# A change to a kernel

A Trainium2 kernel in raw Bass. Each change is traced through the code before it is run; then its result is given, and at the end why.

## The inputs

From the reference program:

~~~python
D_MODEL = 1024
BATCH = 1
SEQ = 512
DEPTH = 2
HEAD_DIM = 64
N_HEADS_A = 8
N_HEADS_B = 8
N_KV_HEADS_B = 2
DILATED_BRANCHES = ((128, 1), (512, 4), (2048, 16))
WINDOW_B = 128
REL_BUCKETS = 32
REL_MAX_DIST = 1024
N_REL_HEADS = N_HEADS_A + N_HEADS_B
D_ATTN_IN = (3 * N_HEADS_A + N_HEADS_B + 2 * N_KV_HEADS_B) * HEAD_DIM
D_ATTN_OUT = (N_HEADS_A + N_HEADS_B) * HEAD_DIM
RWKV_HEAD = 64
RWKV_HEADS = D_MODEL // RWKV_HEAD
DECAY_LORA = 64
AAA_LORA = 64
GATE_LORA = 128
D_FF = 4 * D_MODEL
N_ATTN_LAYERS = (DEPTH + 1) // 2
N_RWKV_LAYERS = DEPTH // 2
NORM_EPS = 1e-6
GN_EPS = 64e-5
NEG_INF = -1e30
F32 = jnp.float32
DEPTH_2 = 1
PLE_DIM = 256
S5_WIDTH = 512
S5_GROUP = 16
S5_GROUPS = S5_WIDTH // S5_GROUP
S5_STATE = 64
S5_DT_MIN = 1e-3
S5_DT_MAX = 1e-1
LRU_WIDTH = 1280
LRU_HEADS = 10
LRU_HEAD_DIM = LRU_WIDTH // LRU_HEADS
LRU_C = 8.0
CONV_WIDTH = 4
IN_COLS = 2 * S5_WIDTH + 2 * LRU_WIDTH + 2 * D_MODEL
_drawn_inputs = setup_inputs
def setup_inputs(seed=0):
    out = dict(first_inputs(seed))
    for name, value in second_inputs(seed + 1).items():
        if name != "x":
            out[name + "_2"] = value
    return out
def setup_inputs(seed=0):
    import zlib
    import numpy as np
    out = dict(_drawn_inputs(seed))
    spreads = {}
    factors = {'attn_sink': 8.0,
     'rk_gn_b': 4.613,
     'rk_w1': 5.709,
     'rk_w2': 6.013,
     's5_a_re_2': 64.0,
     's5_a_im_2': 37.576,
     's5_log_dt_2': 45.056,
     's5_b_re_2': 52.864,
     's5_b_im_2': 54.632,
     's5_c_re_2': 52.768,
     's5_c_im_2': 51.952,
     'conv_b_2': 5.697,
     'lru_b_a_2': 44.761,
     'lru_b_x_2': 8.0,
     'g_post_2': 2.849}
    for name, (base, spread) in spreads.items():
        noise = np.random.default_rng([zlib.crc32(name.encode()), seed]).standard_normal(out[name].shape)
        drawn = base * np.exp(spread * noise) if base else spread * noise
        out[name] = __import__('jax').numpy.asarray(drawn.astype(out[name].dtype))
    for name, factor in factors.items():
        out[name] = (out[name] * factor).astype(out[name].dtype)
    return out
~~~

## The kernel

This version passes the check below. Parts that the changes do not touch are left out, as marked.

~~~python
from contextlib import ExitStack
import numpy as np
import concourse.bass as bass
from concourse import mybir
P = 128
SEQ = 512
D = 1024
DT = D // P
FF = 4 * D
FT = FF // P
HEAD = 64
NORM_EPS = 1e-6
# ... lines 13 to 15 left out
UPB = 8
RING = 4
AHEAD = 2
# ... lines 19 to 21 left out
LEVELS = 6
S5W, S5G, S5N = 512, 32, 64
ST = S5G * S5N // P
XT = S5W // P
LRUW = 1280
LT = LRUW // P
CONV = 4
PLE = 256
TWO_PI = 6.283185
PI_BELOW = 3.1415925
ROUND = 1.5 * 2.0 ** 23
ROUND12 = 1.5 * 2.0 ** 11
TURN_PARTS = [6.28125, 0.0019350051879882812, 3.01991598196e-07]
DECAY = float(np.exp(-0.5))
SINK_W = 3 * P + SEQ
SINK_AT = 4
PAD = SEQ + 2
LPAD = SEQ + CONV - 1
F32 = mybir.dt.float32
F32R = mybir.dt.float32r
ALU = mybir.AluOpType
ACT = mybir.ActivationFunctionType
AX = mybir.AxisListType
DENSE = [
    ("qk", 13, DT), ("v", 5, DT), ("attn_out", DT, DT),
    ("up0a", FT // 2, DT), ("down0a", DT, FT // 2), ("up0b", FT // 2, DT), ("down0b", DT, FT // 2),
    ("r", DT, DT), ("lora_w", 1, DT), ("k", DT, DT), ("lora_a", 1, DT), ("lora_g", 2, DT), ("rv", DT, DT), ("o", DT, DT),
    ("up1a", FT // 2, DT), ("down1a", DT, FT // 2), ("up1b", FT // 2, DT), ("down1b", DT, FT // 2),
    ("w_in", 2 * XT + 2 * LT + 2 * DT, DT), ("lru", 2 * LT, 1), ("glu", 2 * XT, XT), ("w_bs", DT, XT), ("w_bl", DT, LT), ("w_out", DT, DT), ("ple", DT, PLE // P), ("gate", DT, DT),
# ... lines 51 to 57 stand in the diff
    for name, n, k in DENSE:
        first_block[name], first_tile[name] = len(last_tile), tile
        units = n * k
        for b in range(-(-units // UPB)):
            last = min(units, (b + 1) * UPB) - 1
            if b < LED.get(name, 0) - 1:
                lead_count[len(last_tile)] = len(lead_count) + 1
            last_tile.append(tile + last // k + 1)
            split += name in SPLIT
            split_count.append(split)
        tile += n
    return first_block, first_tile, last_tile, split_count, lead_count
FIRST_BLOCK, FIRST_TILE, LAST_TILE, SPLIT_COUNT, LEAD_COUNT = plan()
SHAPE = {name: (n, k) for name, n, k in DENSE}
NBLOCKS = len(LAST_TILE)
IN_TILES = ([("s5x", x) for x in range(XT)] + [("lrux", x) for x in range(LT)] + [("gs", x) for x in range(DT)]
            + [("gl", x) for x in range(DT)] + [("s5g", x) for x in range(XT)] + [("lrug", x) for x in range(LT)])
IN_COLUMN = {"s5x": 0, "s5g": XT, "lrux": 2 * XT, "lrug": 2 * XT + LT, "gs": 2 * XT + 2 * LT, "gl": 2 * XT + 2 * LT + DT}
FOLDED = (2, 6)
JOINED = (3, 7)
# ... lines 78 to 83 stand in the diff
LOW_BY_VECTOR += [FIRST_BLOCK["gate"] + b for b in range(2)]
LOW_BY_VECTOR += [FIRST_BLOCK["r"] + b for b in range(2, DT)] + [FIRST_BLOCK["k"] + b for b in range(4)]
LOW_BY_VECTOR += [FIRST_BLOCK["w_in"] + b for b in range(2, 4)]
def normed_before(n):
    return DT * (n - sum(f < n for f in FOLDED))
def means_before(n):
    return sum(1 if f in FOLDED else 6 if f in JOINED else 0 if f - 1 in JOINED else 2 if f % 2 else DT for f in range(n))
def crossed_sum(x):
    return 4 * x - 2 if x else 1
def added_sums(x):
    return 4 * x + 1
def summed(n):
    return DT - 1 if n in FOLDED else crossed_sum(DT - 1) + 1 if n in JOINED else DT - 2 if n % 2 else 0
def sums_before(n):
    return sum(summed(f) for f in range(n))
BLOCKS = SEQ // P
GATED = 2 * DT + XT + LT
S5_PAIRS = ST // 2
def s5_in_after(p):
    return XT + 3 * p
def s5_out_after(p):
    return XT + 4 + 3 * p
COLS = {}
_at = 0
for _name, _n in [("norm_g", 8 * DT), ("mu_prev", 6 * DT), ("mu_next", 6 * DT), ("k_k", DT), ("k_a", DT),
                  ("r_k", DT), ("gn_w", DT), ("gn_b", DT), ("w0", 2 * DT), ("a0", 2 * DT), ("g_pre", DT),
                  ("g_post", DT), ("a_re", ST), ("a_im", ST), ("log_dt", ST), ("s5_d", XT),
                  ("conv_w", CONV * LT), ("conv_b", LT), ("b_a", LT), ("b_x", LT), ("lam", LT),
# ... lines 112 to 162 left out
def program(nc, t, out):
    ctx = ExitStack()
    with ctx:
# ... lines 166 to 175 left out
        ring_lo = rounded("ring_lo", ring, RING * BLOCK)
        ring_hi = ctx.enter_context(nc.sbuf_tensor("ring_hi", [P, RING * BLOCK], F32R))
        h = sb("h", DT * SEQ)
        u = sb("u", DT * PAD)
        u_lo = rounded("u_lo", u, DT * PAD)
        cols = sb("cols", NCOLS)
        consts = sb("consts", NCONST)
        sq = sb("sq", 2 * SEQ)
        spare = sb("spare", SEQ)
        small = sb("small", 64)
        der = sb("der", 6 * DT + DT + 8 * ST + 2 * LT)
        s5c = sb("s5c", ST * 2 * 32)
        arena = sb("arena", ARENA)
        ps = ctx.enter_context(nc.psum_tensor("ps", [P, 8 * SEQ], F32))
        lines_dram = nc.dram_tensor("bias_lines", [16, 2 * SEQ], F32)
        tables_dram = nc.dram_tensor("s5_tables", [ST, P, 2 * SEQ], F32)
        top = [0]
        def take(width):
            a = arena[:, top[0]:top[0] + width]
            top[0] += width
            assert top[0] <= ARENA, top[0]
            return a
        def take_rounded(name, width):
            take(width)
            return rounded(name, arena, width, top[0] - width)
        def take_parts(name, width):
            value, low = take(width), rounded(name + "_lo", arena, width, top[0] - width)
            return value, low, take_rounded(name + "_hi", width)
        def bank(b, width=SEQ):
            return ps[:, b * SEQ:b * SEQ + width]
        def out_bank(name, j):
            return bank(j if LEAD <= j < LED.get(name, 0) else (FIRST_TILE[name] + j) % 2)
        def tile(buf, i):
            return buf[:, bass.ts(i, SEQ)]
        def u_tile(i, shift=0):
            return u[:, bass.ds(i * PAD + 1 + shift, SEQ)]
        def u_lo_tile(i):
            return u_lo[:, bass.ds(i * PAD + 1, SEQ)]
        def col(name, i=0):
            return cols[:, bass.ds(COLS[name] + i, 1)]
        def const(name, i=0, width=P):
            return consts[:, CONSTS[name] + i * width:CONSTS[name] + (i + 1) * width]
        def square_tile(n, x):
            if n in FOLDED:
                return tile(wbuf, x)
            return u_tile(x) if n % 2 else sq[:, x % 2 * SEQ:(x % 2 + 1) * SEQ]
        def root(n):
            at = 32 if n in JOINED else 57 if n - 1 in JOINED else 48
            return small[:, at:at + BLOCKS]
        def root_inverse(n):
            at = 44 if n - 1 in JOINED else 52
            return small[:, at:at + BLOCKS]
        joined_square = small[:, 12:12 + BLOCKS]
        def spread_bank(n):
            return bank(7 if n - 1 in JOINED else 6)
        def joined_tile(c, x):
            return (u_tile(x), sq[:, min(x, 1) * SEQ:(min(x, 1) + 1) * SEQ], tile(by_gain, x))[c]
        def joined_mean(c):
            return bank(5)[:, (c - 1) * BLOCKS:c * BLOCKS] if c else bank(7)[:, 0:BLOCKS]
        def of_head(a, e):
            return a[e * HEAD:(e + 1) * HEAD, :]
        def chunks(a):
            return a.rearrange("p (c s) -> p c s", c=NCH)
# ... lines 239 to 251 left out
        wbuf = take(DT * SEQ)
# ... lines 253 to 260 left out
        pt_sb = [wbuf[:, n * SEQ:(n + 1) * SEQ] for n in range(4)]
# ... lines 262 to 269 left out
        tmp0 = bias0 + ST * 128
        top[0] = stage0
        mid, mid_lo, mid_hi = take_parts("mid", FT // 2 * SEQ)
        by_gain = take(DT * SEQ)
        mlp_u_hi = rounded("mlp_u_hi", arena, DT * SEQ, top[0] - DT * SEQ)
        relu = [take(SEQ) for _ in range(2)]
        turn_a, turn_b = [take(SEQ) for _ in range(2)], [take(SEQ) for _ in range(2)]
        turn_cs = [take(2 * SEQ) for _ in range(2)]
        top[0] = stage0
        rT = wbuf
        y_lo = rounded("y_lo", arena, DT * SEQ)
        k_mix_hi = rounded("k_mix_hi", arena, DT * SEQ, top[0])
        y_hi = rounded("y_hi", arena, DT * SEQ, top[0])
        kk = take(DT * SEQ)
        kTr = take(DT * SEQ)
        r_mix_hi = rounded("r_mix_hi", arena, DT * SEQ, top[0])
        vTr = take(DT * SEQ)
        lo_w, lo_a = take(SEQ), take(SEQ)
        lo_g = [take(SEQ) for _ in range(2)]
        lora2 = take(6 * P)
        pair0 = top[0]
        r_mix_lo = rounded("r_mix_lo", arena, DT * SEQ, top[0])
        k_mix_lo = rounded("k_mix_lo", arena, DT * SEQ, top[0] + DT * SEQ)
        mix_r, mix_k = [take(DT * SEQ) for _ in range(2)]
        mixes = [mix_r, kTr, mix_k, mix_r, vTr, mix_k]
        mix_parts = {0: (r_mix_hi, r_mix_lo), 2: (k_mix_hi, k_mix_lo)}
        top[0] = pair0
        ring_hi_values = rounded("ring_hi_values", ring_hi, RING * BLOCK, dtype=F32)
        of_u, of_ring, of_ring_hi = [[b[:, n * SEQ:(n + 1) * SEQ] for n in range(RING * BLOCK // SEQ)]
                                     for b in (u, ring, ring_hi_values)]
        over_mixes = [take(SEQ) for _ in range(2 * DT)]
        beside = [take(SEQ) for _ in range((ARENA - top[0]) // SEQ - 1)] + [spare[:, :]]
        FEATURES = ["al", "ro", "ka", "be", "kd", "g"]
        homes = [of_u + of_ring_hi[4:], of_ring_hi[0:4] + over_mixes[0:8]]
        feats = [[{name: home[6 * d + n] for n, name in enumerate(FEATURES)} for d in range(2)] for home in homes]
        R = [{"T": over_mixes[12 + d], "L": of_ring[4 + d], "X": of_ring[6 + d], "TT": of_ring[d]} for d in range(2)]
        o_sb, dev = beside[2:4], beside[4:6]
        joined = [arena[:, pair0 + (8 + 2 * d) * SEQ:pair0 + (10 + 2 * d) * SEQ].rearrange("p (n s) -> p n s", n=2)
                  for d in range(2)]
        for d in range(2):
            R[d]["Ma"], R[d]["alT"] = over_mixes[8 + 2 * d], over_mixes[9 + 2 * d]
            R[d]["M0"], R[d]["M1"] = [over_mixes[14:16], beside[0:2]][d]
            R[d]["Q"], R[d]["step"], R[d]["S"] = R[d]["Ma"], R[d]["alT"], R[d]["T"]
        v_u = [[sq[:, e * SEQ:(e + 1) * SEQ] for e in range(2)], of_ring[2:4]]
        p_end = [[take(NCH) for _ in range(2)] for _ in range(2)]
        def over_pairs(body):
            def of_pair(i):
                return (lambda per, c=0: i * per + c) if 0 <= i < DT else None
            for i in range(DT):
                body(i % 2, of_pair(i), of_pair(i - 1), of_pair(i + 1))
        def pair_tile(buf, n):
            return buf[:, bass.ds(n(SEQ), SEQ)]
        def pair_col(name, n, d=0):
            return cols[:, bass.ds(n(1, COLS[name] + d * DT), 1)]
        top[0] = stage0
        in_u_hi = rounded("in_u_hi", arena, DT * SEQ)
        s5x = take(XT * SEQ)
        gs_lo = rounded("gs_lo", arena, DT * SEQ, top[0])
        gs = take(DT * SEQ)
        gl = take(DT * SEQ)
        late = arena[:, top[0]:top[0] + DT * SEQ]
        lrux = take(LT * LPAD)
        take(-LT * LPAD % 8)
        s5_at = top[0]
# ... lines 334 to 347 left out
        rate = [tile(wbuf, n) for n in range(DT)] + [sq[:, n * SEQ:(n + 1) * SEQ] for n in range(2)]
# ... lines 349 to 373 left out
        y_ready, y_taken = sem("y_ready"), sem("y_taken")
# ... lines 375 to 377 left out
        def _(sp):
# ... lines 379 to 447 left out
            b0, t0 = FIRST_BLOCK["w_in"], FIRST_TILE["w_in"]
# ... lines 449 to 475 left out
        def _(pe):
            def dense(name, rhs, steps=1, rhs_ready=None, after=None, lead=None, midway=None):
# ... lines 478 to 480 left out
                wide = LED.get(name, 0)
                def product(i, j, x):
# ... lines 483 to 486 left out
                            pe.wait_ge(sem("weights_split"), i * (per * k // UPB) + SPLIT_COUNT[b])
# ... lines 488 to 493 left out
                    y = out_bank(name, j)
# ... lines 495 to 507 left out
                def step(i):
                    first = 0
                    if lead is not None:
                        first = wide or LEAD
                        for x in range(k):
                            lead(x)
                            for j in range(first):
                                if x == 0 and j < LEAD:
# ... lines 516 to 544 left out
            def mean_columns(squares, first, last, out=bank(7)):
                for b in range(BLOCKS):
                    mm = nc.tensor.matmul(out[:, b:b + 1], squares[:, b * P:(b + 1) * P], const("mean", 0, 1),
                                          start=first and b == 0, stop=last and b == BLOCKS - 1)
# ... lines 549 to 648 left out
                pe.wait_ge(sem("weights_split"), SPLIT_COUNT[b])
# ... lines 650 to 710 left out
            first, last = (lambda per, c=0: c), (lambda per, c=0: (DT - 1) * per + c)
# ... lines 712 to 750 left out
            def each_scored(d, F):
                for c in range(NCH):
                    for e in range(2):
                        rows, crossed, at = slice(e * HEAD, (e + 1) * HEAD), slice((1 - e) * HEAD, (2 - e) * HEAD), slice(c * CH, (c + 1) * CH)
                        chain = nc.tensor.matmul(B[d][crossed, at], F["al"][rows, at], F["be"][rows, at], start=True, stop=True)
                        if c == NCH - 1 and e == 1:
                            chain.then_inc(sem("scores_ready"), 1)
                        direct = nc.tensor.matmul(C[d][rows, at], F["ka"][rows, at], F["al"][rows, at], start=True, stop=True)
                direct.then_inc(sem("scores_ready"), 1)
            def each_turned_al(d, F, v=None):
                for c in range(NCH):
                    for e in range(2):
# ... lines 763 to 767 left out
                        mm = nc.tensor.matmul(A[d][crossed, at], F["al"][rows, at], const("eye", 0, CH)[rows, :], start=True, stop=True)
# ... lines 769 to 779 left out
            def each_stacked(outs, F, b, whole=True):
                for c in range(NCH):
                    at = slice(c * CH, (c + 1) * CH)
                    for name, crossed in (("ka", False), ("be", True)):
# ... lines 784 to 796 left out
            def out_variances(n):
                for d in range(2):
                    pe.wait_ge(sem("o_squared"), n(2, d + 1))
                    nc.tensor.matmul(O[d], const("head_sum"), dev[d], start=True, stop=True
                                     ).then_inc(sem("var_ready"), 1)
            def pair(parity, n, prev, nxt):
                F = feats[parity]
                def bonus_quarter(x, q):
# ... lines 805 to 808 left out
                    for e in range(2):
                        rows = slice(e * HEAD, (e + 1) * HEAD)
                        mm = nc.tensor.matmul(C[x][rows, at], const("head_sum")[rows, rows], F[x]["kd"][rows, at], start=True, stop=True)
                    if q == 3:
                        mm.then_inc(sem("bonus_ready"), 1)
                if prev:
                    pe.wait_ge(sem("bonus_done"), prev(2, 2))
# ... lines 816 to 825 left out
                for l in range(1, LEVELS):
# ... lines 827 to 839 left out
                    for d in range(2):
# ... lines 841 to 854 left out
                        if prev and l == 1 and d == 1:
                            pe.wait_ge(sem("v_turned"), n(1, 1))
                            out_variances(prev)
                        if l == 3:
# ... lines 859 to 866 left out
                            each_stacked([C[d], O[d]], F[d], F[d]["ro"]).then_inc(sem("scores_ready"), 1)
# ... lines 868 to 878 left out
                def states_added(d):
                    for j in range(NCH - 1):
                        _, at = of_step(j, d)
                        for e in range(2):
                            mm = nc.tensor.matmul(B[d][e * HEAD:(e + 1) * HEAD, at], F[d][("ka", "be")[e]][:, at], v_u[d][e][:, at],
# ... lines 884 to 891 left out
                def state_outputs(j, d):
                    _, at = of_step(j, d)
                    for e in range(2):
                        rows = slice(e * HEAD, (e + 1) * HEAD)
                        mm = nc.tensor.matmul(O[d][rows, at], R[d]["S"][rows, at], F[d]["ro"][rows, at],
# ... lines 897 to 906 left out
                def step_matrices(d):
                    for j in range(1, NCH - 1):
                        _, at = of_step(j, d)
                        for e in range(2):
                            rows, crossed = slice(e * HEAD, (e + 1) * HEAD), slice((1 - e) * HEAD, (2 - e) * HEAD)
                            mm = nc.tensor.matmul(C[d][rows, at], R[d]["Q"][crossed, at], F[d][("ka", "be")[e]][crossed, at],
# ... lines 913 to 933 left out
                states_added(1)
                if nxt:
                    pe.wait_ge(sem("z_taken"), nxt(6, 6))
                for d in range(2):
                    own_outputs(d)
                for j in range(1, NCH):
                    for d in range(2):
                        _, at = of_step(j, d)
                        pe.wait_ge(sem("state_ready"), n(14, 2 * (j - 1) + d + 1))
                        if j == NCH - 1:
                            continue
                        if j == 1:
                            pe.wait_ge(sem("inner_added"), n(6, 3 + d))
                        for e in range(2):
                            rows = slice(e * HEAD, (e + 1) * HEAD)
                            mm = nc.tensor.matmul(B[d][rows, at], R[d]["step"][rows, at], R[d]["S"][rows, at],
                                                  start=False, stop=True, skip_group_check=True)
                        mm.then_inc(sem("s_ready_rw"), 1)
                    if j == 1:
                        read_by_outputs(1)
                    for d in range(2):
                        if j == 2:
                            pe.wait_ge(sem("inner_added"), n(6, 5 + d))
                        if j > 1:
                            state_outputs(j - 1, d)
                    if j < 5:
                        bonus_quarter((j - 1) // 2, 2 * ((j - 1) % 2))
                        bonus_quarter((j - 1) // 2, 2 * ((j - 1) % 2) + 1)
# ... lines 962 to 969 stand in the diff
            mean_square(5, DT - 1)
            unit_products(2)
            spread_root(5)
            unit_products(16)
            mlp(1, 6)
            def s5_in(p):
                if p == 0:
                    pe.wait_ge(sem("s5b_landed"), 16)
                else:
                    pe.wait_ge(sem("s5_in_taken"), 4 * p)
                pe.wait_ge(y_taken, FIRST_TILE["w_in"] + max(p // 2 + 1, LED["w_in"]))
                for x in range(2):
                    for j in (2 * p, 2 * p + 1):
                        m, rows = j // 4, slice(j % 4 * 32, j % 4 * 32 + 32)
                        mm = nc.tensor.matmul(bank(2 + 2 * (j % 2) + x), s5b[rows, (2 * m + x) * P:(2 * m + x + 1) * P],
                                              tile(s5x, m)[rows, :], start=True, stop=True)
                mm.then_inc(sem("s5_in"), 1)
            def s5_out(p):
                m = p // 2
                if p % 2 == 0 and m >= 2:
                    pe.wait_ge(sem("s5_skipped"), m - 1)
                pe.wait_ge(sem("s5_part"), 3 * (2 * p + 2))
                for n in range(4):
                    for j in (2 * p, 2 * p + 1):
                        rows = slice(j % 4 * 32, j % 4 * 32 + 32)
                        w = s5c[:, j * 64 + n // 2 * 32:j * 64 + (n // 2 + 1) * 32]
                        v = s5_pair(j, n in (1, 3))
                        v = v[:, 0:SEQ] if n in (0, 3) else v[:, SEQ:2 * SEQ]
# ... lines 998 to 1006 left out
            dense("w_in", lambda x: (tile(in_u_hi, x), u_lo_tile(x)), lead=split_tile(3), after=s5_slot)
# ... lines 1008 to 1032 left out
        def _(act):
            def squares(n, x, src):
                if n % 2 == 0 and n not in FOLDED and x >= 2:
                    act.wait_ge(sem("sq_used"), means_before(n) + x - 1)
                nc.scalar.activation(square_tile(n, x), src, ACT.Square).then_inc(sem("sq_ready"), 1)
            def split_high(b, i=0, step=0):
                slot = slice(b % RING * BLOCK, (b % RING + 1) * BLOCK)
                act.wait_ge(landed[b % RING], i * (16 * step // RING) + 16 * (b // RING + 1))
                nc.scalar.activation(ring_hi[:, slot], ring[:, slot], ACT.Copy).then_inc(sem("weights_high"), 1)
            def split_u_high(n, u_hi):
                for x in range(DT):
                    if n - 1 in JOINED:
                        act.wait_ge(sem("normed"), normed_before(n - 1) + min(2 * x + 3, 2 * DT))
                    else:
                        act.wait_ge(sem("normed"), normed_before(n) + x + 1)
                    nc.scalar.activation(tile(u_hi, x), u_tile(x), ACT.Copy).then_inc(sem("u_high"), 1)
            def load_root():
                nc.scalar.activation(small[:, 56:57], const("eps", 3, 1), ACT.Sqrt)
            def root_mean(n):
                act.wait_ge(sem("sq_used"), means_before(n) + 4 if n in JOINED else means_before(n + 1))
                if n:
                    act.wait_ge(sem("root_inverted"), n)
                nc.scalar.activation(root(n), bank(7)[:, 0:BLOCKS], ACT.Sqrt, bias=const("eps", 0, 1)).then_inc(sem("rms_ready"), 1)
            def joined_root(n):
                act.wait_ge(sem("sq_summed"), sums_before(n))
                nc.scalar.activation(root(n), joined_square, ACT.Sqrt).then_inc(sem("rms_ready"), 1)
            def pre_norm(n):
                for x in range(DT):
                    if n == 0:
                        act.wait_ge(sem("x_loaded"), 16)
                    else:
                        act.wait_ge(sem("h_ready"), (n // 2 - 1) * DT + x + 1)
                    if n in FOLDED:
                        g = col("norm_g", n * DT + x)
                        nc.scalar.activation(tile(mlp_u_hi, x), tile(h, x), ACT.Copy, scale=g).then_inc(sem("u_high"), 1)
# ... lines 1068 to 1082 stand in the diff
            def take_tile(name, x, dst, func=ACT.Copy, **kw):
                act.wait_ge(y_ready, FIRST_TILE[name] + x + 1)
                nc.scalar.activation(dst, out_bank(name, x), func, **kw).then_inc(y_taken, 1)
            act.wait_ge(sem("x_loaded"), 16)
            for x in range(3):
                squares(0, x, tile(h, x))
            act.wait_ge(sem("cols_loaded"), 16)
            nc.scalar.activation(derived(DT_, ST), cols[:, COLS["log_dt"]:COLS["log_dt"] + ST], ACT.Exp
                                 ).then_inc(sem("dt_exp"), 1)
            for x in range(3, DT):
                squares(0, x, tile(h, x))
                if x < 3 + AHEAD + 1:
                    split_high(x - 3)
            act.wait_ge(sem("consts_loaded"), 16)
            root_mean(0)
            split_u_high(0, attn_u_hi)
            act.wait_ge(sem("s5_angles"), 1)
            nc.scalar.activation(derived(MAG, ST), derived(X_, ST), ACT.Exp).then_inc(sem("s5_exp"), 1)
            nc.scalar.activation(tmp(0), derived(X_, ST), ACT.Tanh, scale=0.5).then_inc(sem("s5_exp"), 1)
            act.wait_ge(sem("lam_abs"), 1)
            nc.scalar.activation(tmp(10)[:, 0:LT], tmp(9)[:, 0:LT], ACT.Exp, scale=-1.0).then_inc(sem("s5_exp"), 1)
            nc.scalar.activation(tmp(1), derived(TH_, ST), ACT.Sin).then_inc(sem("s5_exp"), 1)
            nc.scalar.activation(tmp(2), derived(TH_, ST), ACT.Sin, scale=0.5).then_inc(sem("s5_exp"), 1)
            for x in range(DT):
                if x:
                    split_high(x + AHEAD)
                if x == 2:
                    act.wait_ge(sem("lines_summed"), 2)
                    act.dma_start(lines_dram[:, :], line_sb).then_inc(sem("lines_stored"), 16)
                act.wait_ge(y_ready, FIRST_TILE["qk"] + x + 1)
                nc.scalar.activation(by_block(tile(qT, x))[:, :, ::-1], by_block(bank((FIRST_TILE["qk"] + x) % 2)), ACT.Copy,
                                     scale=float(HEAD) ** -0.5).then_inc(y_taken, 1)
            for x in range(5):
                split_high(DT + x + AHEAD)
                take_tile("qk", DT + x, tile(kT, x))
            for x in range(5):
                split_high(DT + 5 + x + AHEAD)
# ... lines 1120 to 1134 left out
            def turned(n):
# ... lines 1136 to 1138 left out
                nc.scalar.activation(pt_sb[n % 4][:, 0:key_width(n)], bank(4 + n % 2, key_width(n)), ACT.Copy
                                     ).then_inc(sem("pt_taken"), 1)
            def output_high(idx):
                act.wait_ge(sem("o_ready"), 4 * (idx + 1))
                nc.scalar.activation(by_block(tile(attnT_hi, idx // 2 + idx % 2 * 4)), head_output(idx), ACT.Copy
# ... lines 1144 to 1153 left out
            take_out("attn_out", 1, splits=AHEAD)
            def turn_table(j):
# ... lines 1156 to 1165 left out
                nc.scalar.activation(c, c, ACT.Copy, scale=-2.0, bias=1.0).then_inc(sem("table_step"), 1)
                act.wait_ge(sem("table_step"), 4 * j + 4)
                act.dma_start(tables_dram[j], cs).then_inc(sem(f"table_stored_{j % 2}"), 16)
            def mlp(n, first_norm):
                split_high(FIRST_BLOCK[f"up{n}a"] + AHEAD)
                pre_norm(first_norm)
                split_high(FIRST_BLOCK[f"up{n}a"] + AHEAD + 1)
                def positive(j, i=0):
# ... lines 1174 to 1177 left out
                    nc.scalar.activation(relu[j % 2], out_bank(name, j % (FT // 2)), ACT.Relu).then_inc(sem("relu_ready"), 1)
                def mid_high(j, i=0):
                    act.wait_ge(sem("mid_ready"), i * 8 + (n * FT + j + 1))
                    at = bass.ds(i * (8 * SEQ) + j % (FT // 2) * SEQ, SEQ)
                    nc.scalar.activation(mid_hi[:, at], mid[:, at], ACT.Copy).then_inc(sem("mid_high"), 1)
                for half, part in enumerate("ab"):
                    b0 = FIRST_BLOCK[f"up{n}{part}"]
                    if half == 0:
                        split_high(b0 + RING)
                        for j in range(WIDE):
                            positive(j)
                        for j in range(WIDE, FT // 2):
                            split_high(b0 + j + AHEAD)
# ... lines 1191 to 1193 left out
                    else:
                        with act.Fori(0, 2) as i:
                            for j in range(8):
                                split_high(b0 + j + AHEAD, i, 8)
# ... lines 1198 to 1200 left out
                    for x in range(DT):
                        for b in range(b0 + 2 * x + AHEAD, b0 + 2 * x + 2 + AHEAD):
                            split_high(b)
                        if half == 0:
# ... lines 1205 to 1207 left out
                            nc.scalar.activation(tile(wbuf, x), bank((t0 + x) % 2), ACT.Copy).then_inc(y_taken, 1)
                            if n == 1 and x < DT - 2:
                                turn_table(2 * x)
                        else:
                            act.wait_ge(y_taken, t0 + x + 1)
                            squares(first_norm + 1, x, tile(wbuf, x))
                            g = col("norm_g", (first_norm + 1) * DT + x)
                            nc.scalar.activation(joined_tile(2, x), tile(wbuf, x), ACT.Square, scale=g).then_inc(sem("sq_ready"), 1)
# ... lines 1216 to 1222 left out
            split_high(FIRST_BLOCK["r"] + AHEAD)
            split_high(FIRST_BLOCK["r"] + AHEAD + 1)
            act.wait_ge(sem("mu_ready"), 1)
            def mix_start(m, x):
# ... lines 1227 to 1233 left out
                nc.scalar.activation(tile(mixes[m], x), u_tile(x), ACT.Copy, scale=der[:, at:at + 1]
                                     ).then_inc(sem("mix_started"), 1)
            def mix_high(m, x):
                act.wait_ge(sem("mixed"), m * DT + x + 1)
                nc.scalar.activation(tile(mix_parts[m][0], x), tile(mixes[m], x), ACT.Copy).then_inc(sem("mix_high"), 1)
            def mix_starts(m):
                for x in range(DT):
                    mix_start(m, x)
                    if m == 0:
                        mix_high(m, x)
                        if x >= 4:
                            split_high(FIRST_BLOCK["r"] + x)
            def take_split(name, dst, after, beside=None, early=0):
                b0 = FIRST_BLOCK[name]
                wide = LED[name]
                for b in range(b0 + RING + early, b0 + wide + AHEAD):
                    split_high(b)
                for x in range(DT):
                    if wide <= x < DT - AHEAD:
                        split_high(b0 + x + AHEAD)
                    if after is not None and x >= DT - AHEAD:
                        split_high(FIRST_BLOCK[after] + x + AHEAD - DT)
                    take_tile(name, x, tile(dst, x))
# ... lines 1257 to 1268 left out
            def kk_square(x):
                if x >= 2:
                    act.wait_ge(sem("kk_summed"), x - 1)
                nc.scalar.activation(sq[:, x % 2 * SEQ:(x % 2 + 1) * SEQ], tile(kTr, x), ACT.Square,
# ... lines 1273 to 1276 left out
            def feature(n, F, step, d, b=3):
                act.wait_ge(sem("z_ready"), n(6, 2 * step + d + 1))
                z = bank(4 * d + b)
                if step == 0:
                    nc.scalar.activation(F[d]["ka"], z, ACT.Sigmoid, bias=pair_col("w0", n, d)
                                         ).then_inc(sem("z_taken"), 1)
                elif step == 1:
                    nc.scalar.activation(F[d]["be"], z, ACT.Sigmoid, bias=pair_col("a0", n, d)
                                         ).then_inc(sem("z_taken"), 1)
                else:
                    nc.scalar.activation(F[d]["g"], z, ACT.Copy).then_inc(sem("z_taken"), 1)
# ... lines 1288 to 1290 left out
            def decays(n, F, d):
                act.wait_ge(sem("decay_scanned"), n(2, d + 1))
                nc.scalar.activation(F[d]["ka"], F[d]["ro"], ACT.Exp, scale=DECAY).then_inc(sem("decays_ready"), 1)
                act.wait_ge(sem("decays_ready"), n(4, 2 * d + 1))
                nc.scalar.activation(F[d]["ro"], F[d]["ro"], ACT.Exp, scale=-DECAY).then_inc(sem("decays_ready"), 1)
            def take_value(x):
                take_tile("rv", x, tile(vTr, x))
            first, last = (lambda per, c=0: c), (lambda per, c=0: (DT - 1) * per + c)
            mix_starts(0)
            mix_starts(1)
            take_split("r", rT, "k", k_mix_beside, LED["r"] + AHEAD - RING)
            split_high(FIRST_BLOCK["k"] + AHEAD)
# ... lines 1303 to 1305 left out
            split_high(FIRST_BLOCK["k"] + AHEAD + 1)
            for x in range(5, DT):
                mix_high(2, x)
            take_split("k", kTr, None, lora_mixes_beside)
# ... lines 1310 to 1343 left out
            def taken(dst, src, name):
                nc.scalar.activation(dst, src, ACT.Copy).then_inc(sem(name), 1)
# ... lines 1346 to 1354 left out
            def y_high(n):
                act.wait_ge(sem("pair_done"), n(1, 1))
                nc.scalar.activation(pair_tile(y_hi, n), pair_tile(rT, n), ACT.Copy).then_inc(sem("y_high"), 1)
# ... lines 1358 to 1361 left out
            def pair(parity, n, prev, nxt):
                F, G = feats[parity], feats[1 - parity]
# ... lines 1364 to 1371 left out
                for l in range(1, LEVELS):
# ... lines 1373 to 1385 left out
                    if l == 4:
                        for d in range(2):
                            act.wait_ge(sem("scores_ready"), n(11, 10 + d))
                            taken(F[d]["ka"], bank(4 * d + 2), "turned")
                            taken(F[d]["be"], bank(4 * d + 3), "turned")
# ... lines 1391 to 1398 left out
                act.wait_ge(sem("inner_ready"), n(8, 3))
                taken(chunks(R[0]["Q"]), parts(0)[:, :, 1, :], "inner_taken")
                for e in range(2):
                    ins = nc.scalar.activation(of_head(chunks(v_u[0][e]), 1 - e), of_head(parts(0), 1 - e)[:, :, 0, :], ACT.Copy)
                ins.then_inc(sem("inner_taken"), 1)
                for j in range(NCH - 1):
                    for d in range(2):
                        c = j if d == 0 else NCH - 1 - j
                        to = c + 1 if d == 0 else c - 1
                        act.wait_ge(sem("s_ready_rw"), n(14, 2 * j + d + 1))
                        if j == 0:
                            act.wait_ge(sem("p_end_ready"), n(2, d + 1))
                        nc.scalar.activation(R[d]["S"][:, to * CH:(to + 1) * CH], bank(4 * d + 1)[:, c * CH:(c + 1) * CH], ACT.Identity,
                                             scale=p_end[parity][d][:, c:c + 1]).then_inc(sem("state_ready"), 1)
                    if nxt and j == 0:
                        decays(nxt, G, 1)
                    if prev and j == 3:
                        y_high(prev)
                    if nxt and nxt(1) < DT - 1 and j == NCH - 2:
                        nc.scalar.preload_act_table_set("sigmoid_and_others")
                    if not nxt and j in (4, 5):
                        split_high(FIRST_BLOCK["o"] + j - 4)
                if prev:
                    act.wait_ge(sem("pair_done"), n(1))
                for d in range(2):
                    act.wait_ge(sem("o_ready_rw"), n(2, d + 1))
                    taken(o_sb[d], bank(4 * d + 3), "o_copied")
            over_pairs(pair)
            nc.scalar.preload_act_table_set("natural_log_exp_and_others")
# ... lines 1428 to 1435 stand in the diff
            split_u_high(8, in_u_hi)
            t0 = FIRST_TILE["w_in"]
            for n, (name, x) in enumerate(IN_TILES):
                if n == 0:
                    for b in range(RING, LED["w_in"] + AHEAD):
                        split_high(FIRST_BLOCK["w_in"] + b)
                if LED["w_in"] <= n < len(IN_TILES) - AHEAD:
                    split_high(FIRST_BLOCK["w_in"] + n + AHEAD)
                act.wait_ge(y_ready, t0 + n + 1)
                src = out_bank("w_in", n)
                if name == "s5x":
                    nc.scalar.activation(tile(s5x, x), src, ACT.Copy).then_inc(y_taken, 1)
                elif name == "lrux":
                    nc.scalar.activation(lrux[:, x * LPAD + CONV - 1:(x + 1) * LPAD], src, ACT.Copy).then_inc(y_taken, 1)
                elif name in ("gs", "gl"):
                    nc.scalar.activation(tile(gs if name == "gs" else gl, x), src, ACT.Sigmoid).then_inc(y_taken, 1)
                else:
                    k = n - XT - LT - 2 * DT
                    if k == 0:
                        act.wait_ge(sem("s5_out"), S5_PAIRS)
                    if k >= 2:
                        act.wait_ge(y_taken, t0 + n - 1)
                    nc.scalar.activation(sgt[k % 2], src, ACT.Sigmoid).then_inc(sem("silu_sigmoid"), 1)
                    if k == 5:
                        for m in range(XT):
                            act.wait_ge(sem("s5_skipped"), m + 1)
                            nc.scalar.activation(tile(s5x, m), tile(s5x, m), ACT.Gelu_apprx_tanh).then_inc(sem("gelu_ready"), 1)
            t0 = FIRST_TILE["lru"]
            act.wait_ge(y_taken, t0)
# ... lines 1465 to 1497 left out
            for x in range(DT):
                if x == 4:
                    act.wait_ge(sem("p_loaded"), 16)
                    nc.scalar.activation(pT_hi[:, :], pT, ACT.Copy).then_inc(sem("p_high"), 1)
                if x in (6, 7):
                    split_high(b0 + x - 6)
                act.wait_ge(sem("merged"), x + 1)
                nc.scalar.activation(tile(in_u_hi, x), tile(gs, x), ACT.Copy).then_inc(sem("merged_high"), 1)
            take_out("w_out", 9, late, splits=2)
            b0 = FIRST_BLOCK["gate"]
            def high_of_h(x):
                act.wait_ge(sem("h_ready"), 4 * DT + x + 1)
                nc.scalar.activation(tile(in_u_hi, x), tile(h, x), ACT.Copy).then_inc(sem("h_high"), 1)
            for x in range(DT):
                take_tile("ple", x, tile(gl, x))
                if x in (0, 1):
                    split_high(b0 + x)
                if x >= 3:
                    high_of_h(x - 3)
            split_high(b0 + 2)
            for x in range(DT - 3, DT):
                high_of_h(x)
            split_high(b0 + 3)
            for x in range(DT):
# ... lines 1522 to 1525 left out
                if x == 1:
                    split_high(b0 + 4)
                if 2 <= x < DT - 4:
                    split_high(b0 + x + 4)
                if x == 1:
                    split_high(b0 + 5)
        @block.vector
        def _(dve):
# ... lines 1534 to 1546 left out
            def scaled(g, x, src, dst, by=bank(6)):
                V_.scalar_tensor_tensor(out=dst, in0=src, scalar=col(g[0], g[1] + x), in1=by,
# ... lines 1549 to 1568 left out
            def crossed(n, x):
# ... lines 1570 to 1572 left out
                V_.scalar_tensor_tensor(out=joined_tile(1, x), in0=tile(wbuf, x), scalar=col("norm_g", n * DT + x), in1=tile(h, x),
# ... lines 1574 to 1592 left out
            def branch_scaled(n, x):
                scaled(("norm_g", n * DT), x, tile(wbuf, x), tile(wbuf, x))
            def branch_added(n, x, normed):
                dve.wait_ge(sem("normed"), normed_before(n) + normed)
                V_.tensor_tensor(tile(h, x), tile(h, x), tile(wbuf, x), ALU.add).then_inc(sem("h_ready"), 1)
# ... lines 1598 to 1606 left out
                dve.wait_ge(sem("weights_split"), SPLIT_COUNT[b] - 1)
                V_.tensor_tensor(ring_lo[:, slot], ring[:, slot], ring_hi[:, slot].bitcast(F32), ALU.subtract
                                 ).then_inc(sem("weights_split"), 1)
            def post_norm(n, g, buf=wbuf, split=None):
# ... lines 1611 to 1755 left out
            def mlp(n, first_norm):
                def evacuate(part, j, i=0):
# ... lines 1758 to 1760 left out
                    TT(mid[:, at], out_bank(f"up{n}{part}", j), relu[j % 2], ALU.mult).then_inc(y_taken, 1)
# ... lines 1762 to 1793 left out
                for x in range(DT):
# ... lines 1795 to 1797 left out
                    TT(tile(wbuf, x), tile(wbuf, x), bank((t0 + x) % 2), ALU.add).then_inc(y_taken, 1)
# ... lines 1799 to 1848 left out
            for n in range(DT + 2):
# ... lines 1850 to 1855 left out
                if n >= 2:
                    x = n - 2
                    dve.wait_ge(sem("kk_inverse"), x + 1)
                    STT(out=tile(kk, x), in0=tile(kTr, x), scalar=col("k_k", x), in1=tile(kk, x),
# ... lines 1860 to 1863 left out
            def decay_sums(n, F, d):
                r = F[d]
                dve.wait_ge(sem("z_taken"), n(6, 1 + d))
                src, dst = (r["ka"], r["ro"]) if d == 0 else (r["ka"][:, ::-1], r["ro"][:, ::-1])
                V_.tensor_tensor_scan(dst, const("carry", 0, SEQ), src, 0.0, ALU.mult, ALU.add
                                      ).then_inc(sem("decay_scanned"), 1)
            def kd_factor(n, F, d):
                dve.wait_ge(sem("z_taken"), n(6, 3 + d))
                TS(F[d]["kd"], F[d]["be"], pair_col("k_a", n), der[:, bass.ds(n(1, OMKA), 1)], ALU.mult, ALU.add
                   ).then_inc(sem("kd_factor"), 1)
            def decayed_kk(n, F, ends_at, d):
                r = F[d]
                to, at, first = [(slice(1, CH), slice(0, CH - 1), 0), (slice(0, CH - 1), slice(1, CH), CH - 1)][d]
                al, by = chunks(r["al"]), chunks(pair_tile(kk, n))
                dve.wait_ge(sem("decays_ready"), n(4, 2 * (d + 1)))
                V_.tensor_copy(ends_at[d], ends(r["ro"], d)).then_inc(sem("p_end_ready"), 1)
                STT(out=al[:, :, to], in0=chunks(r["ro"])[:, :, at], scalar=-1.0, in1=by[:, :, to],
                    op0=ALU.mult, op1=ALU.mult)
                TS(al[:, :, first], by[:, :, first], -1.0, None, ALU.mult).then_inc(sem("al_ready"), 1)
            def decayed_r(n, F, d):
                dve.wait_ge(sem("p_end_ready"), n(2, d + 1))
                dve.wait_ge(sem("al_ready"), n(2, d + 1))
                TT(F[d]["ro"], F[d]["ro"], pair_tile(rT, n), ALU.mult).then_inc(sem("features_v"), 1)
            def bonus_terms(n, F, d):
                r = F[d]
                dve.wait_ge(sem("features_p"), n(2, d + 1))
                STT(out=r["kd"], in0=r["kd"], scalar=pair_col("r_k", n), in1=pair_tile(rT, n), op0=ALU.mult,
# ... lines 1891 to 1895 left out
            def out_bonus(n, F, d):
                dve.wait_ge(sem("bonus_ready"), n(2, d + 1))
                TT(F[d]["al"], pair_tile(vTr, n), bank(4 * d + 2), ALU.mult).then_inc(sem("bonus_done"), 1)
# ... lines 1899 to 1901 left out
            def out_with_bonus(n, F, d):
                dve.wait_ge(sem("o_scaled"), n(2, d + 1))
                dve.wait_ge(sem("bonus_done"), n(2, d + 1))
                STT(out=o_sb[d], in0=o_sb[d], scalar=pair_col("gn_w", n), in1=F[d]["al"], op0=ALU.mult, op1=ALU.add
# ... lines 1906 to 1917 left out
            def pair(parity, n, prev, nxt):
                F, G = feats[parity], feats[1 - parity]
# ... lines 1920 to 1975 left out
                for d in range(2):
                    dve.wait_ge(sem("inner_ready"), n(8, 7 + d))
                    used = slice(1, NCH) if d == 0 else slice(0, NCH - 1)
                    ro = chunks(F[d]["ro"])[:, used]
                    TT(ro, ro, chunks(bank(4 * d))[:, used], ALU.add).then_inc(sem("inner_added"), 1)
# ... lines 1981 to 1992 left out
            first, last = (lambda per, c=0: c), (lambda per, c=0: (DT - 1) * per + c)
# ... lines 1994 to 2003 left out
            for d in range(2):
                out_scaled(last, d)
            for d in range(2):
                out_with_bonus(last, final, d)
            for d in range(2):
                out_gated(last, final, d)
            out_summed(last)
            y_low(last)
            sum_squares(5)
            post_norm(5, ("norm_g", 5 * DT), kTr, split=2)
            mlp(1, 6)
            branch_scaled(7, 0)
            for y in range(DT + 1):
# ... lines 2017 to 2026 left out
                if y in (3, 5):
                    split_low("w_in", 2 + (y == 5))
            t0 = FIRST_TILE["w_in"]
# ... lines 2030 to 2079 left out
            for k in range(XT + LT):
                dst = tile(s5g, k) if k < XT else tile(lrug, k - XT)
# ... lines 2082 to 2084 left out
                TT(dst, bank((t0 + first + k) % 2), sgt[k % 2], ALU.mult).then_inc(y_taken, 1)
# ... lines 2086 to 2149 left out
        def _(pool):
# ... lines 2151 to 2158 left out
                    pool.wait_ge(sem("weights_split"), SPLIT_COUNT[b] - 1)
                pool.wait_ge(sem("weights_high"), i * step + SPLIT_COUNT[b])
                G.tensor_tensor(ring_lo[:, slot], ring[:, slot], ring_hi[:, slot].bitcast(F32), ALU.subtract
                                ).then_inc(sem("weights_split"), 1)
# ... lines 2163 to 2167 left out
            for b in range(FIRST_BLOCK["attn_out"] + AHEAD):
# ... lines 2169 to 2176 left out
            for b in range(FIRST_BLOCK["attn_out"] + AHEAD, FIRST_BLOCK["up0a"]):
                split_low(b)
            split_stream(FIRST_BLOCK["up0a"], FIRST_BLOCK["r"])
# ... lines 2180 to 2183 left out
            def features(n, F, d):
                r = F[d]
                pool.wait_ge(sem("kd_factor"), n(2, d + 1))
                G.tensor_tensor(r["kd"], r["kd"], pair_tile(kTr, n), ALU.mult).then_inc(sem("kd_ready"), 1)
                G.tensor_tensor(r["be"], r["be"], pair_tile(kk, n), ALU.mult).then_inc(sem("rate_kk"), 1)
                pool.wait_ge(sem("decays_ready"), n(4, 2 * (d + 1)))
                pool.wait_ge(sem("rate_kk"), n(2, d + 1))
                G.tensor_tensor(r["be"], r["be"], r["ka"], ALU.mult).then_inc(sem("be_ready"), 1)
                pool.wait_ge(sem("be_ready"), n(2, d + 1))
                pool.wait_ge(sem("kd_ready"), n(2, d + 1))
                G.tensor_tensor(r["ka"], r["ka"], r["kd"], ALU.mult).then_inc(sem("features_p"), 1)
# ... lines 2195 to 2215 left out
            split_stream(FIRST_BLOCK["o"], FIRST_BLOCK["w_in"])
            b0 = FIRST_BLOCK["w_in"]
            split_low(b0)
            split_low(b0 + 1)
            pool.wait_ge(y_ready, FIRST_TILE["w_in"])
# ... lines 2221 to 2250 left out
def lay_out(**inputs):
# ... lines 2252 to 2259 left out
    both = lambda w: np.concatenate([w[0, 0], w[0, 1]], axis=1)
# ... lines 2261 to 2263 left out
    w_in = units(a["w_in_2"][0])
    parts = {"qk": units(qk), "v": units(v), "attn_out": units(wo),
             "lora_w": units(both(a["rk_w1"])), "lora_a": units(both(a["rk_a1"])), "lora_g": units(both(a["rk_g1"])),
             "r": units(a["rk_w_r"][0]), "k": units(a["rk_w_k"][0]), "rv": units(a["rk_w_v"][0]), "o": units(a["rk_w_o"][0]),
             "w_in": np.stack([w_in[IN_COLUMN[name] + x] for name, x in IN_TILES]), "glu": units(glu), "w_bs": units(a["w_bs_2"][0]), "lru": lru,
# ... lines 2269 to 2275 left out
    for name, n, k in DENSE:
        wide = LED.get(name, 0)
# ... lines 2278 to 2322 left out
~~~

## The check

Each version is built for the chip and then run in the instruction-level simulator with its race detector on. The run must end, and the outputs must be finite and agree with the reference within bounds. A version can fail by a data race, a semaphore race, a deadlock, NaN or inf, wrong values, a read of memory that it has not written, or a refusal by the build. The simulator fills memory that was never written with NaN and refuses most reads of bytes that still belong to an earlier tile. The race detector takes semaphore waits and drains, with what follows from them, as order. Queue order serves between TensorE's matmuls and transposes, except in the row-tile case below; on another engine it does not order a compute instruction's write after an earlier compute instruction's read, whatever the distance. It also counts as data races, when nothing orders them, two engines on one PSUM bank and 32-partition quadrant, reads included; two matmuls from different row tiles of one tiling mode into one bank and quadrant; and two Pool instructions in which different Q7 cores both read or both write the same 16 partitions, the cores being counted from each operand's start partition. A wait on an engine's compute instruction covers its earlier compute instructions. Most reads of SBUF or PSUM bytes last written under another tensor's name are refused, padding included.

## Change 1, to the kernel above

~~~diff
--- before.py
+++ after.py
@@ -51,7 +51,7 @@
 ]
 SPLIT = {"qk", "v", "attn_out", "r", "k", "o", "w_in", "up0a", "down0a", "up0b", "down0b", "up1a", "down1a", "up1b", "down1b",
          "w_out", "ple", "gate"}
-LED = {"up0a": 3, "r": 6, "k": 3, "up1a": 3, "w_in": 4}
+LED = {"up0a": 3, "r": 6, "k": 3, "o": 3, "up1a": 3, "w_in": 4}
 def plan():
     first_block, first_tile, last_tile, split_count, lead_count = {}, {}, [], [], {}
     tile = split = 0
@@ -78,6 +78,7 @@
 MIXES = [("r", 0), ("lora_w", 1), ("k", 2), ("lora_a", 4), ("lora_g", 5), ("rv", 3)]
 NORM_STEPS = 6
 LATE_TABLES = 3
+OUT_SUMS_AT = 2
 LEAD = 2
 WIDE = 3
 LOW_BY_VECTOR = []
@@ -962,8 +963,9 @@
                 for d in range(2):
                     state_outputs(NCH - 1, d).then_inc(sem("o_ready_rw"), 1)
             over_pairs(pair)
-            out_variances(last)
             def last_outputs(x):
+                if x == OUT_SUMS_AT:
+                    out_variances(last)
                 pe.wait_ge(sem("y_split"), x + 1)
             dense("o", lambda x: (tile(y_hi, x), tile(y_lo, x)), lead=last_outputs, midway=summed_squares(5))
             unit_products(5)
@@ -1068,15 +1070,13 @@
                     squares(n, x, tile(h, x))
                 if n not in FOLDED:
                     root_mean(n)
-            def take_out(name, n, dst=wbuf, splits=0, splits_next=False):
+            def take_out(name, n, dst=wbuf, splits=0, ahead=AHEAD):
                 for x in range(DT):
-                    if splits_next and x >= DT - AHEAD:
-                        split_high(FIRST_BLOCK[name] + x + AHEAD)
-                    if splits and x + AHEAD < DT + splits:
-                        split_high(FIRST_BLOCK[name] + x + AHEAD)
+                    if splits and x + ahead < DT + splits:
+                        split_high(FIRST_BLOCK[name] + x + ahead)
                     act.wait_ge(y_ready, FIRST_TILE[name] + x + 1)
-                    squares(n, x, bank((FIRST_TILE[name] + x) % 2))
-                    nc.scalar.activation(tile(dst, x), bank((FIRST_TILE[name] + x) % 2), ACT.Copy).then_inc(y_taken, 1)
+                    squares(n, x, out_bank(name, x))
+                    nc.scalar.activation(tile(dst, x), out_bank(name, x), ACT.Copy).then_inc(y_taken, 1)
                     if x == DT - 2:
                         load_root()
                 root_mean(n)
@@ -1428,8 +1428,9 @@
             out_squares(last)
             out_logs(last)
             out_inverses(last)
+            split_high(FIRST_BLOCK["o"] + AHEAD)
             y_high(last)
-            take_out("o", 5, kTr, splits=AHEAD)
+            take_out("o", 5, kTr, splits=AHEAD, ahead=AHEAD + 1)
             mlp(1, 6)
             split_high(FIRST_BLOCK["w_in"] + AHEAD)
             split_high(FIRST_BLOCK["w_in"] + AHEAD + 1)
~~~

### Trace

1. The diff, hunk by hunk.
- `LED` gains `"o": 3`. This alters `plan()`, `LEAD_COUNT`, the weight layout in `lay_out`, `wide` in `dense` and `out_bank("o", 2)`.
- `OUT_SUMS_AT = 2` is a new constant.
- On PE, `out_variances(last)` moves from before `dense("o", ...)` into `last_outputs`, at x == 2. It touches `O[d]` and waits on `o_squared`.
- On ACT, `take_out` loses `splits_next`, gains `ahead`, and reads through `out_bank(name, x)`.
- On ACT, `split_high(FIRST_BLOCK["o"] + AHEAD)` is placed before `y_high(last)`, and `take_out("o", ...)` runs with `ahead=3`. This touches a `ring_hi` slot.

2. Block numbers. The sizes before "o" are 13 + 5 + 8 + 16·4 = 90 blocks up to "r". Then r 8, lora_w 1, k 8, lora_a 1, lora_g 2 and rv 8 give `FIRST_BLOCK["o"]` = 118. Since 118 % 4 = 2, blocks 118, 119, 120 and 121 use slots 2, 3, 0 and 1. A slot is 8·128 = 1024 columns, which is two 512-column tiles.

3. Are the ACT splits still each made once and in order? During the last pair, `j in (4, 5)` splits 118 and 119. The new line splits 120. `take_out` with ahead 3 and splits 2 has `x + 3 < 10`, so x = 0..6 gives 121..127. Before, ahead 2 gave x = 0..7 and 120..127. The set and order are the same, so the `weights_high` counts agree.

4. Does `out_bank` agree between writer and readers? For tile 2 it returns `bank(2)`. For the other tiles it returns `bank((FIRST_TILE["o"] + j) % 2)`. Both reads in `take_out` use it. "attn_out" and "w_out" are absent from `LED`, so their banks stay as they were. The removed `splits_next` has no printed caller, and the printed calls pass `splits`. Nothing goes wrong here.

5. Could the moved variances deadlock? ACT makes the last inverses from the variances, and only later performs `y_high(last)`. PE needs leads 0 and 1 before x == 2, that is `y_split` 1 and 2, which belong to early pairs. The interleaved units for x = 0 and 1 are 0..5, all in block 118. ACT splits that block inside the last pair and Pool makes its low part in `split_stream(FIRST_BLOCK["o"], ...)`. The variances are therefore reachable before anything that needs y 7. No cycle is seen in the printed lines.

6. What is in banks 0 and 1 when the early products run? Bank 0 was read by DVE in `TT(ro, ro, chunks(bank(4 * d))..., ALU.add)`. PE waited for `inner_added` up to `n(6, 6)` at j == 2, which covers it. Bank 1 is read by ACT in the state step, and PE waits `state_ready` up to `n(14, 14)` at j == 7. Both banks are closed by those waits.

7. What is in bank 2? `bonus_quarter(x, q)` writes `C[x]`. At j = 1 and 2 it runs quarters 0..3 of x = 0 and raises `bonus_ready`. DVE then reads it in `out_bonus`: `TT(F[d]["al"], pair_tile(vTr, n), bank(4 * d + 2), ALU.mult).then_inc(sem("bonus_done"), 1)`. For d = 0 that is bank 2, all 128 partitions.

8. Who keeps PE off bank 2 until that read ends? Between pairs it is `pe.wait_ge(sem("bonus_done"), prev(2, 2))`, which runs only under `if prev`, for the earlier pair. For the last pair no later pair exists. In the old code the first PE act after the pairs was `out_variances(last)`, waiting `o_squared`, and "o" had no third tile in bank 2. The new code enters `dense("o")` at x = 0 with `first = wide` = 3, and j = 2 writes `bank(2)`.

9. Do other waits carry `bonus_done` for pair 7 to PE? `inner_added` n(6, 6) is waited at j == 2 before the last x = 0 bonus quarters are issued, so it cannot cover a DVE read that follows `bonus_ready`. `state_ready` comes from ACT, whose printed waits in the j loop are `s_ready_rw`, `p_end_ready`, `landed` in `split_high`, and `pair_done` in `y_high(prev)`; `p_end_ready` is an early DVE event, and the `pair_done` waited there is the earlier pair's, raised before `out_bonus` of this pair. `last_outputs(0)` waits `y_split` ≥ 1, met pairs ago. `weights_split` for block 118 comes from Pool, since the printed `LOW_BY_VECTOR` additions are gate, r, k and w_in. The printed pacing test in `dense` names `j < LEAD`, which leaves j = 2 out. The lines after it are left out, and no printed wait there concerns `bonus_done`. `o_squared` is now waited only at x == 2, after the x = 0 and x = 1 products have written bank 2. PE write against DVE read on one bank and quadrant is therefore unordered. The Trainium skill's PSUM page says such overlap is a collision that hardware does not arbitrate.

10. Now the early split. `split_high(120)` writes `ring_hi` slot 0, columns 0..1023. `of_ring_hi[0:4]` heads `homes[1]`, so `feats[1][0]["al"]` is tile 0 and `"ro"` is tile 1, both inside slot 0. Pair 7 has parity 1. `out_bonus` writes `al`, and `out_with_bonus(last, final, d)` reads `in1=F[d]["al"]` after `o_scaled`, which itself needs ACT's inverses. `final` is defined in left-out lines, but the last pair's features are `feats[1]`.

11. Does a wait protect `al`? ACT's `out_inverses(last)` only precedes the DVE scaling. The old split of 120 came after `y_high(last)`, which waits `pair_done` n(1, 1), after the gated sum. The new split lies before it. Its own wait is `landed[0]`, a DMA into `ring`, not `ring_hi`. What SP waits for before that load is left out. Unless it happens to wait on the end of the pair, ACT may overwrite `al` while DVE is still to read it. This is a second race, or wrong values in d = 0 of head pair 7.

12. Is d = 1 or the PSUM of `O` affected? `feats[1][1]` lies in `over_mixes[2:8]`, outside the ring. `O[d]` is banks 3 and 7, untouched by out tiles in banks 0..2. Those are unaffected.

13. Weighing. Layout, counts and progress hold. Two accesses lost their order: the third led tile in bank 2 against `out_bonus`, and `ring_hi` slot 0 against `out_with_bonus`. The bank 2 conflict is met first. The forecast is a data race reported by the detector. The remaining doubt is a wait in left-out lines of `dense` or SP.

Verdict before the run: it fails with a data race (chance of passing: 8 in 100).

### Result

The version failed with a data race.

~~~text
PsumBankConflict: PSUM bank conflict (core 0): PE WRITE(ps) and the earlier DVE READ(ps) both use PSUM bank 2, partitions 0-31, and nothing orders them: the earlier instruction is DVE instruction #1209 and engine PE is only synchronized with DVE instructions through #1208.
Prior Instruction I-21396 : DVE TensorTensor wait:S[bonus_ready]>=15 out=[dt.float32@ring_hi_values_63_set:[[4096, 128], [1, 512]]] in=[dt.float32@arena_set+15872:[[30800, 128], [1, 512]], dt.float32@ps_set+1024:[[4096, 128], [1, 512]]] op=AluOpType.mult  update:S[bonus_done]++1
Current Instruction I-12025 :  PE Matmult wait:S[weights_split]>=107 out=[dt.float32@ps_set+1024:[[4096, 128], [1, 512]]] in=[dt.float32r@y_hi_59_set:[[4096, 128], [1, 512]], dt.float32r@ring_hi_set+2304:[[4096, 128], [1, 128]]] start_tensor_calc=True stop_tensor_calc=False tile_size=(128, 128) tile_position=(0, 0) 
~~~

## Trying a fix

Steps 8 and 9 found it: DVE #1209, waiting `bonus_ready` >= 15, is `out_bonus` of pair 7, d = 0; PE's `weights_split` >= 107 matmul is the third led tile in bank 2. PE needs `bonus_done` 15. Steps 10 and 11 name the second slip: block 120's high split belongs after `y_high(last)`.

~~~diff
--- before.py
+++ after.py
@@ -964,4 +964,5 @@
                     state_outputs(NCH - 1, d).then_inc(sem("o_ready_rw"), 1)
             over_pairs(pair)
+            pe.wait_ge(sem("bonus_done"), last(2, 1))
             def last_outputs(x):
                 if x == OUT_SUMS_AT:
@@ -1429,6 +1430,6 @@
             out_logs(last)
             out_inverses(last)
+            y_high(last)
             split_high(FIRST_BLOCK["o"] + AHEAD)
-            y_high(last)
             take_out("o", 5, kTr, splits=AHEAD, ahead=AHEAD + 1)
             mlp(1, 6)
~~~

`last(2, 1)` is 15, exactly the bank 2 read. `out_bonus` needs only `bonus_ready`, and likely precedes every DVE wait on the moved variances, so no cycle is expected. `y_high(last)` waits for the gated sum, after the last read of `al`; splits stay in order, and block 120 is first needed at x = 5, after the variances. A hidden fault in the left-out SP or `dense` lines remains possible; a pass is likelier. Chance of passing: 80 in 100.

The patched version passed the check.

The run confirms that the two edits together pass; it proves neither alone, and the patched version was not run on a chip. `bonus_done` 15 cures the bank 2 fault. Standing before `dense("o")`, it also holds tiles 0 and 1, which do not use bank 2. Swapping the lines gives up block 120's split before `y_high(last)`; `ahead=AHEAD + 1` stays. The `o_squared` waits stay at x = 2. The forecast's "likely" rests on left-out DVE lines.

## Why change 1 failed

The rule is that a PSUM bank handed to a writer on another engine needs a wait that covers its last reader, directly or through other waits, in the last trip as well. Before the change "o" had no tile in bank 2. `out_variances(last)`, with its `o_squared` waits, also stood ahead of every "o" product; whether those waits cover `out_bonus` rests on left-out lines.

A chip could be harmed: the PSUM skill page makes a TensorE write at the same time as a VectorE read on one bank and quadrant a hardware error, and the write could also overwrite sums not yet read. The collision on a chip is not run.

The trace in hindsight. The forecast was right. Steps 7 to 9 decided it and hold. The first result settles step 9's doubt about left-out lines of `dense`: none orders this pair. The second fault, in steps 10 and 11, was not reported by any run. The patched version moves the split back behind `y_high(last)`, so its pass does not show whether left-out SP waits would have covered it; it stays likely. Step 5 rested partly on left-out lines. The patched version keeps the variances at x = 2 and ran to its end, so progress holds there.

To carry over. When a product gets an extra early PSUM bank right after a software-pipelined loop, check that the last trip's readers of that bank are waited for, since a guard placed in the next trip does not run. When a split into a reused ring slot moves earlier, check which values in that slot are still to be read.
